# A change to a kernel

A Trainium2 kernel in Tile. Each change is traced through the code before it is run; then its result is given, and at the end why.

## The inputs

From the reference program:

~~~python
D_MODEL = 1024
BATCH = 1
SEQ = 512
DEPTH = 1
DEC_BATCH = 8
DEC_SEQ = 16
PAST_LEN = 512
CHUNK = 64
EPS = 1e-6
LRU_WIDTH = 512
LRU_BLOCKS = 8
LRU_BLOCK_DIM = LRU_WIDTH // LRU_BLOCKS
CONV_W = 4
LRU_C = 8.0
N_HEADS = 8
N_KV_HEADS = 2
HEAD_DIM = 64
GQ = N_HEADS // N_KV_HEADS
ATTN_WIDTH = N_HEADS * HEAD_DIM
KV_WIDTH = N_KV_HEADS * HEAD_DIM
WINDOW = 128
WINDOW_CHUNKS = WINDOW // CHUNK
MIX_WIDTH = LRU_WIDTH + ATTN_WIDTH
IN_WIDTH = 2 * LRU_WIDTH + ATTN_WIDTH + 2 * KV_WIDTH
PEER_HEADS = 8
N_KEYS = 128
N_EXPERTS = N_KEYS * N_KEYS
PEER_TOPK = 16
D_QUERY = 256
D_HALF = D_QUERY // 2
PEER_BLOCK = 128
kernel_name = "hymba_rglru_swa_sink_peer_stream_step"
~~~

The reference program's inputs, by name, type and shape:

~~~text
x_prompt: float32 [1, 512, 1024]
x_sample: float32 [8, 16, 1024]
cache_attn_k: float32 [1, 8, 128, 2, 64]
cache_attn_v: float32 [1, 8, 128, 2, 64]
state_conv: float32 [1, 8, 3, 512]
state_lru: float32 [1, 8, 512]
ln1_g: float32 [1, 1024]
w_in: float32 [1, 1024, 1792]
conv_w: float32 [1, 4, 512]
conv_b: float32 [1, 512]
lru_wa: float32 [1, 8, 64, 64]
lru_ba: float32 [1, 512]
lru_wi: float32 [1, 8, 64, 64]
lru_bi: float32 [1, 512]
lru_lambda: float32 [1, 512]
q_norm_g: float32 [1, 64]
k_norm_g: float32 [1, 64]
attn_sinks: float32 [1, 8]
g_lru_out: float32 [1, 512]
g_attn_out: float32 [1, 512]
w_out: float32 [1, 1024, 1024]
ln2_g: float32 [1, 1024]
peer_w_query: float32 [1, 1024, 2048]
peer_sub_keys1: float32 [1, 128, 128]
peer_sub_keys2: float32 [1, 128, 128]
peer_u: float32 [1, 16384, 1024]
peer_v: float32 [1, 16384, 1024]
~~~

## The kernel

This version passes the check below. Parts that the changes do not touch are left out, as marked.

~~~python
from contextlib import ExitStack
import concourse.bass as bass
import concourse.tile as tile
from concourse import mybir
from concourse._compat import with_exitstack
F32 = mybir.dt.float32
F32R = mybir.dt.float32r
F16 = mybir.dt.float16
I32 = mybir.dt.int32
U32 = mybir.dt.uint32
AF = mybir.ActivationFunctionType
ALU = mybir.AluOpType
AX = mybir.AxisListType
P = 128
D = 1024
KD = D // P
S = 512
NB, TS = 8, 16
T = S + NB * TS
NT = T // P
H2 = T // 2
EPS = 1e-6
LW = 512
CT = LW // P
SEG = TS + 3
UL = S + 3 + NB * SEG
XL = UL - 3
SB0 = S + 3
HD = 64
NH, PH, NK, TK = 8, 8, 128, 16
NE = NK * NK
ND = S // P
TG = 16
NCH = S // TG
OB = 8
JG = 8
# ... lines 37 to 42 stand in the diff
    nc = tc.nc
    V, A, G, PE = nc.vector, nc.scalar, nc.gpsimd, nc.tensor
    def open_pool(name, bufs=1, **kw):
        cm = tc.tile_pool(name=name, bufs=bufs, **kw)
        return cm.__enter__(), lambda: cm.__exit__(None, None, None)
    ctx.enter_context(tc.manual_schedule())
    const = ctx.enter_context(tc.tile_pool(name="const", bufs=1))
    stream = ctx.enter_context(tc.tile_pool(name="stream", bufs=2))
    sh = ctx.enter_context(tc.tile_pool(name="sh", bufs=1))
    big = ctx.enter_context(tc.tile_pool(name="big", bufs=1))
    pss, close_pss = open_pool("pss", 1, space=bass.MemoryType.PSUM)
    dram = ctx.enter_context(tc.tile_pool(name="dram", bufs=1, space=bass.MemoryType.DRAM))
    def wide():
        return pss.tile([P, 2, 512], F32, name="pa", tag="pa", bufs=2)
    def bank():
        return pss.tile([P, 512], F32, name="pb", tag="pb", bufs=4)
    def flat(ps):
        return ps.rearrange("p a b -> p (a b)")
    def load(name, shape):
        t = const.tile(shape, F32, name=name)
# ... lines 63 to 69 stand in the diff
    ones = const.tile([P, P], F32, name="ones")
    V.memset(ones, 1.0)
    mhalf = const.tile([P, 5 * 4], F32, name="mhalf")
    V.memset(mhalf, -0.5)
    def load_slab(src):
        raw = stream.tile([P, 2048], F32, name="raw", tag="raw")
        nc.sync.dma_start(raw if len(src.shape) == 2 else raw.rearrange("p (a b) -> p a b", a=2), src)
        return raw
    def high(raw):
        wh = stream.tile([P, 2048], F32R, name="wh", tag="wh")
        A.activation(wh, raw, AF.Copy)
        return wh
    def low(raw, wh, eng):
        wl = stream.tile([P, 2048], F32R, name="wl", tag="wl")
        eng.tensor_sub(wl, raw, wh.bitcast(F32))
        return wl
    def parts(raw, eng):
        wh = high(raw)
        return kc((wh, low(raw, wh, eng)))
    def kc(w, c=256):
        return [x.rearrange("p (k c) -> p k c", c=c) for x in w]
    def proj_T(ps, w, xh, xl, c, ks=range(KD)):
        wh, wl = w
        cs = slice(c * P, (c + 1) * P)
# ... lines 94 to 98 left out
    class Rstd:
        def __init__(self, wk, parts, n, ps=None):
            self.wk, self.parts, self.n, self.m = wk, parts, n, 0
            self.ps = bank() if ps is None else ps
        def square(self, src, on_pool=False):
            sq = self.wk.tile([P, UL], F32, name="sq", tag="sq", bufs=2)[:, :T]
            if on_pool:
                G.tensor_mul(sq, src, src)
            else:
                A.activation(sq, src, AF.Square)
            return sq
        def add(self, sq):
            for t in range(NT):
                PE.matmul(self.ps[:, t:t + 1], sq[:, t * P:(t + 1) * P], ones[:, 0:1],
                          start=(self.m == 0 and t == 0),
                          stop=(self.m == self.parts - 1 and t == NT - 1), skip_group_check=True)
            self.m += 1
        def rows(self):
            wk = self.wk
            v = wk.tile([P, NT], F32, name="rv", tag="rv", bufs=2)
            V.tensor_scalar(v, self.ps[:, :NT], 1.0 / self.n, EPS, op0=ALU.mult, op1=ALU.add)
            r = wk.tile([P, NT], F32, name="rr", tag="rr", bufs=2)
            G.tensor_tensor(r, v, mhalf[:, :NT], ALU.pow)
            return r
        def spread(self, r):
            wk = self.wk
            dg = wk.tile([P, NT, P], F32, name="dg", tag="t640", bufs=3)
            V.tensor_mul(dg, ident[:, None, :].to_broadcast([P, NT, P]),
                         r[:, :, None].to_broadcast([P, NT, P]))
            rb = wk.tile([P, T], F32, name="rb", tag="rb")
            for t0, t1 in ((0, 4), (4, 5)):
                pr = bank()[:, :(t1 - t0) * P]
# ... lines 131 to 146 stand in the diff
    kv_ps = [kv_ps[t // 2][:, t % 2, :256] for t in range(4)] + [bank()[:, :256]]
    def project_rows(w, k, t, ps):
        wh, wl = w
        ts_ = slice(t * P, (t + 1) * P)
        for n, (a, b) in enumerate(((xh, wh), (xl, wh), (xh, wl))):
            PE.matmul(ps, a[:, k, ts_], b[:, k, :],
                      start=(k == 0 and n == 0), stop=(k == KD - 1 and n == 2))
    w_kv = [stream.tile([P, 2048], dt, name=tag, tag=tag) for tag, dt in (("raw", F32), ("wh", F32R), ("wl", F32R))]
    sq = None
    for k in range(KD):
# ... lines 157 to 166 left out
                               op0=ALU.mult, op1=ALU.subtract)
        for t in range(NT):
            project_rows(kc(w_kv[1:]), k, t, kv_ps[t])
        if sq is not None:
# ... lines 171 to 184 stand in the diff
        bd = wk.tile([P, CT, P], F32, name=name)
        V.memset(bd, 0.0)
        gates.append(bd)
    qo = big.tile([P, KD, T], F32, name="qo", tag="acc")
    qT, oT = qo[:, 0:4, :], qo[:, 4:8, :]
    kT = wk.tile([P, 2, T], F32, name="kT")
    v_sb = wk.tile([P, NT, P], F32, name="v_sb")
    qkv, stats = {}, {}
    def heads_rows(c, t, ps):
        nh = 4 if c < 2 else 2
        if t == 0:
# ... lines 196 to 202 stand in the diff
        nh = 4 if c < 2 else 2
        raw, ss = qkv[c], stats[c]
        V.tensor_scalar(ss, ss, 1.0 / HD, EPS, op0=ALU.mult, op1=ALU.add)
        rq = wk.tile([P, NT, nh], F32, name="rq", tag="rq", bufs=2)
# ... lines 207 to 212 stand in the diff
            for t in range(t0, t1):
                PE.transpose(pt[:, (t - t0) * P:(t - t0 + 1) * P],
                             src[:, t, 2 * pair:2 * pair + 2, :].rearrange("p h d -> p (h d)"), ident)
# ... lines 216 to 222 stand in the diff
        for s in range(2):
            nc.sync.dma_start(bd[s * 64:(s + 1) * 64, :, s * 64:(s + 1) * 64], i[name][s])
    twice = wk.tile([P, NT, 4, HD], F32, name="twice", tag="twice")
# ... lines 226 to 246 stand in the diff
        rows = slice(b * TS, (b + 1) * TS)
        nc.sync.dma_start(o["nks"][b, P - TS:, :], kn[rows, 1].rearrange("p h d -> p (h d)"))
# ... lines 249 to 266 stand in the diff
    nsink_s = wk.tile([P, 1], F32, name="nsink_s")
    c8 = wk.tile([P, CT], F32, name="c8")
    nc8 = wk.tile([P, CT], F32, name="nc8")
# ... lines 270 to 274 left out
        A.activation(sp[0], sp[0], AF.Exp, scale=-1.0)
        V.tensor_scalar(sp[1], sp[0], 2.0, None, op0=ALU.add)
# ... lines 277 to 282 left out
        V.scalar_tensor_tensor(sp[3], sp[3], 1.0, sp[1], op0=ALU.add, op1=ALU.mult)
        V.tensor_scalar(sp[0], lam, -1.0, 0.0, op0=ALU.mult, op1=ALU.max)
        V.scalar_tensor_tensor(c8, sp[3], 2.0, sp[0], op0=ALU.mult, op1=ALU.add)
        V.tensor_scalar(c8, c8, 8.0, None, op0=ALU.mult)
        V.tensor_scalar(nc8, c8, -1.0, None, op0=ALU.mult)
        V.tensor_scalar(nsink, small["sinks"], -1.0, None, op0=ALU.mult)
# ... lines 289 to 293 left out
    hs, xcs, rg, lru = {}, {}, {}, {}
    X = slice(0, XL)
    def convolve(ct, ps):
# ... lines 297 to 309 left out
        for j in range(1, 4):
            V.scalar_tensor_tensor(xc[:, X], u[:, j:j + XL], cw[:, ct, j:j + 1], xc[:, X],
                                   op0=ALU.mult, op1=ALU.add)
# ... lines 313 to 329 stand in the diff
            G.tensor_mul(ig[:, X], ig[:, X], xcs[ct][:, X])
            A.activation(a[:, X], r[:, X], AF.Exp, scale=nc8[:, ct:ct + 1])
            A.activation(r[:, X], r[:, X], AF.Tanh, scale=c8[:, ct:ct + 1])
    def lru_weight(pair):
        for ct in pair:
            r, ig, a, q = rg[ct]
            V.tensor_mul(q[:, X], a[:, X], a[:, X])
            V.scalar_tensor_tensor(q[:, X], q[:, X], 1.0, r[:, X], op0=ALU.add, op1=ALU.mult)
    def lru_root(pair):
        for ct in pair:
            A.activation(rg[ct][3][:, X], rg[ct][3][:, X], AF.Sqrt)
    def lru_scan(pair):
        for ct in pair:
            r, ig, a, q = rg[ct]
# ... lines 344 to 356 stand in the diff
        V.tensor_mul(lg.rearrange("p (a b) -> p a b", a=2), ps[:, :, :H2],
                     rb1.rearrange("p (a b) -> p a b", a=2))
# ... lines 359 to 434 stand in the diff
        def __init__(self, hb):
            self.hb = hb
        def scores(self):
            self.pv = [bank()[:, :2 * KL].rearrange("p (b k) -> p b k", b=2) for _ in range(2)]
            for b4 in range(4):
                b = 4 * self.hb + b4
                own = slice(S + b * TS, S + (b + 1) * TS)
                for g in range(2):
                    for hp in range(2):
                        q = qs[rows2[hp], g, b].rearrange("p a t -> p (a t)")
                        r = slice((2 * g + hp) * 32, (2 * g + hp + 1) * 32)
# ... lines 446 to 645 stand in the diff
    for name in ("sk1", "sk2"):
        t = ta.tile([P, NK], F32, name=name)
        nc.sync.dma_start(t, i[name])
# ... lines 649 to 651 left out
    tq, close_tq = open_pool("tq")
# ... lines 653 to 674 left out
    U = {}
    def u_load(c):
        U[c] = [load_slab(i["u"][c]), None, None]
# ... lines 678 to 714 stand in the diff
    query_keys(2 * PH - 1)
    close_tq()
    Gd = dram.tile([NG, P, NCH, JG, TG], F32, name="Gd")
    Ad = [dram.tile([P, JG, S], F32, name=f"Ad{n}", tag=f"Ad{n}") for n in range(NG)]
    tb, close_tb = open_pool("tb")
    iof = tb.tile([P, TK], F32, name="iof")
    G.iota(iof, pattern=[[1, TK]], base=0, channel_multiplier=0, allow_small_or_imprecise_dtypes=True)
    io4 = tb.tile([P, NK, 4], F16, name="io4")
    G.iota(io4, pattern=[[1, NK], [0, 4]], base=0, channel_multiplier=0, allow_small_or_imprecise_dtypes=True)
    pieces = []
    keep = {}
    def piece(cost, dve, pool=None, pe=None, act=None):
        pieces.append((cost, pool, dve, pe, act))
    def select(t):
        d = {}
# ... lines 730 to 789 left out
            V.tensor_sub(tr[:, 3], d["pt"][:, 0], tr[:, 0])
# ... lines 791 to 798 left out
            def cols(m):
                return tr[:, m, t0:t0 + OB].rearrange("p (g t) -> p g t", t=4)[:, :, None, :] \
                    .to_broadcast([P, OB // 4, NK, 4])
# ... lines 802 to 830 left out
    matrix(0)
    select(2)
    matrix(1)
# ... lines 834 to 845 stand in the diff
                             in_offset=bass.IndirectOffsetOnAxis(ap=rowi[:, c:c + 1], axis=0))
    def consume(n):
        row = rows.pop(n)
        if n < NO // 2:
            V.scalar_tensor_tensor(row, row, 1.0, xrow, op0=ALU.mult, op1=ALU.mult,
                                   accum_out=dots[:, n:n + 1])
# ... lines 852 to 857 left out
    NS = NK // 2
# ... lines 859 to 873 left out
        n0, n1 = [min(NO, NO * (x - first) // (2 * NS - 2 - first)) for x in (c, c + 1)]
# ... lines 875 to 880 left out
    Pv = {}
    def v_load(c):
        Pv[c] = [load_slab(i["v"][2 * c:2 * c + 2].rearrange("j p d -> p j d")), None, None]
    p2 = None
    ga = {}
# ... lines 886 to 891 left out
                     pa.tile([P, JG, S], F32, name="at", tag=ta_))
        gt, at = ga[g]
# ... lines 894 to 896 left out
    W = {}
    def weigh(c):
        gt, at = ga[2 * c // JG]
# ... lines 900 to 911 left out
    act = {}
    pending = None
    for p in plan[0]:
# ... lines 915 to 921 stand in the diff
    for c in range(NS):
        if c + 2 < NS:
            u_load(c + 2)
# ... lines 925 to 929 left out
        act[c] = ap_.tile([P, 2, S], F32, name="act", tag="act")
        if pending:
            gelu_out(*pending)
        if c == NS - 1:
            weigh(0)
        own_work(c)
        put(*((U, c + 1) if c + 1 < NS else (Pv, 0)), G)
        placing = [p for p in (plan[c - 1] if c else []) if p[3]]
        for n in range(2):
            if c or n:
                u_block(c, n)
            if n == 0:
                for p in placing[:2]:
# ... lines 943 to 956 left out
        if p2 is None and c > 1 and not any(plan[c - 1:]):
            close_tb()
            close_ta()
            p2 = ctx.enter_context(tc.tile_pool(name="p2", bufs=1))
# ... lines 961 to 964 left out
    vps = ctx.enter_context(tc.tile_pool(name="vps", bufs=1, space=bass.MemoryType.PSUM))
    po = [vps.tile([P, 2, 512], F32, name=f"po{t}") for t in range(ND)]
# ... lines 967 to 978 left out
            res = p2.tile([P, ND, D], F32, name="res", tag="gt")
            nc.sync.dma_start(res, Hd.rearrange("t p d -> p t d"))
        wh, wl = W[c]
# ... lines 982 to 993 left out
        for hf in range(2):
# ... lines 995 to 1001 left out
def lay_out(x_prompt, x_sample, cache_attn_k, cache_attn_v, state_conv, state_lru, ln1_g, w_in,
# ... lines 1003 to 1006 left out
    def cols(a):
        return a.reshape(-1, P).T
    def slabs(w, p=P):
        n = w.shape[1] // 256
        return w.reshape(KD, P, n, 256).transpose(2, 1, 0, 3).reshape(n, P, KD * 256)
# ... lines 1012 to 1015 left out
    kcT = cache_attn_k[0].transpose(3, 0, 2, 1)
    sinks = attn_sinks[0]
    u = peer_u[0].reshape(NK, NK // 2, 2, KD, P).transpose(1, 4, 3, 2, 0)
# ... lines 1019 to 1027 stand in the diff
        "wi": lru_wi[0].reshape(CT, 2, HD, HD).transpose(1, 2, 0, 3),
        "st_conv": state_conv[0].reshape(NB, 3, CT, P).transpose(3, 2, 0, 1),
        "st_lru": state_lru[0].reshape(NB, CT, P).transpose(2, 1, 0),
        "gq": np.tile(q_norm_g[0], 2)[:, None], "gk": np.tile(k_norm_g[0], 2)[:, None],
        "gkb": np.tile(k_norm_g[0], (P, 1)), "sinks": np.tile(sinks, (P, 1)),
# ... lines 1033 to 1054 left out
    ncv = r["ncv"].transpose(2, 3, 1, 0).reshape(NB + 1, 3, LW)
    nlr = r["nlr"].transpose(2, 1, 0).reshape(NB + 1, LW)
# ... lines 1057 to 1062 left out
~~~

## The check

Each version is built for the chip and then run in the instruction-level simulator with its race detector on. The run must end, and the outputs must be finite and agree with the reference within bounds. A version can fail by a data race, a semaphore race, a deadlock, NaN or inf, wrong values, a read of memory that it has not written, or a refusal by the build. The simulator fills memory that was never written with NaN and refuses most reads of bytes that still belong to an earlier tile. Tile gives a tile its slot at its first write; tiles of one tag take their slots in the order in which the code first writes them, while other ready work may be reordered; a deadlock over slots is found when the kernel is built.

## Change 1, to the kernel above

~~~diff
--- before.py
+++ after.py
@@ -37,6 +37,7 @@
 NG = NK // JG
 RING = 7
 NEG = -3.0e38
+FAR = -2.0 ** 100
 GSC = 16384.0
 @with_exitstack
 def hybrid_layer(ctx: ExitStack, tc: tile.TileContext, i, o):
@@ -63,7 +64,7 @@
         nc.sync.dma_start(t, i[name])
         return t
     g1 = load("g1", [P, KD])
-    jp = const.tile([P, P], I32, name="jp")
+    jp = big.tile([P, P], I32, name="jp", tag="acc")
     G.iota(jp, pattern=[[1, P]], base=0, channel_multiplier=-1)
     ident = const.tile([P, P], F32, name="ident")
     V.tensor_scalar(ident, jp, 0.0, None, op0=ALU.is_equal)
@@ -131,16 +132,19 @@
                 PE.matmul(pr, ones, dg[:, t0:t1, :].rearrange("p a b -> p (a b)"), start=True, stop=True)
                 A.activation(rb[:, t0 * P:t1 * P], pr, AF.Copy)
             return rb
-    def norm_split(wk, src, g, rb, xh, xl, k):
-        xn = wk.tile([P, T], F32, name="xn", tag="t640", bufs=3)
-        V.scalar_tensor_tensor(xn, src, g, rb, op0=ALU.mult, op1=ALU.mult)
-        A.activation(xh[:, k, :], xn, AF.Copy)
-        (V, G)[k % 2].tensor_sub(xl[:, k, :], xn, xh[:, k, :].bitcast(F32))
-        return xn
     def parts_tile():
         return (sh.tile([P, KD, T], F32R, name="xh", tag="xh"),
                 sh.tile([P, KD, T], F32R, name="xl", tag="xl"))
     wk, close_wk = open_pool("wk")
+    mask_q = wk.tile([P, P], F32R, name="mask_q")
+    mask_k = wk.tile([P, 2 * P], F32R, name="mask_k")
+    for m in (mask_q, mask_k):
+        G.memset(m.bitcast(F32), 0.0)
+    for r in (0, 64):
+        G.memset(mask_q[r:r + 1, 0:64].bitcast(F32), 1.0)
+        G.memset(mask_k[r:r + 1, 192:256].bitcast(F32), FAR)
+        G.memset(mask_q[r + 32:r + 33, 64:128].bitcast(F32), 1.0)
+        G.memset(mask_k[r + 32:r + 33, 0:64].bitcast(F32), FAR)
     xh, xl = parts_tile()
     rs1 = Rstd(wk, KD, D)
     kv_ps = [wide(), wide()]
@@ -171,14 +175,27 @@
             rs1.add(sq)
         sq = rs1.square(x, on_pool=True)
     rs1.add(sq)
-    raw_q = [load_slab(i["w_qkv"][0])]
+    order = [i["w_qkv"][0], i["w_u"][0], i["w_u"][1], i["w_qkv"][1], i["w_gate"][0], i["w_gate"][1]] \
+        + [i["w_out"][n] for n in range(4)] + [i["w_query"][n] for n in range(PH)]
+    slab_raw, slabs = [], []
+    def fetch_slab():
+        n = len(slab_raw)
+        if n < len(order):
+            slab_raw.append(load_slab(order[n]))
+    def next_slab(eng):
+        raw = slab_raw[len(slabs)]
+        wh = high(raw)
+        slabs.append((wh, low(raw, wh, eng)))
+        fetch_slab()
+    fetch_slab()
     small = {}
     for name, shape in (("gk", [P, 1]), ("gq", [P, 1]), ("gkb", [P, HD]), ("conv_w", [P, CT, 4]),
                         ("conv_b", [P, CT]), ("lam", [P, CT]), ("st_conv", [P, CT, NB, 3]),
                         ("sinks", [P, NH]), ("sink_s", [P, 1]), ("lru_ba", [P, CT]), ("lru_bi", [P, CT]),
-                        ("st_lru", [P, CT, NB]), ("gl", [P, CT]), ("ga", [P, CT]), ("g2", [P, KD])):
+                        ("st_lru", [P, CT, NB]), ("gl", [P, CT]), ("ga", [P, CT])):
         small[name] = load(name, shape)
-    w_q = [parts(raw_q[0], V)]
+    fetch_slab()
+    next_slab(V)
     r1 = rs1.rows()
     gates = []
     for name in ("wa", "wi"):
@@ -196,7 +213,7 @@
             qkv[c] = wk.tile([P, NT, 4, HD], F32, name="qraw", tag="pT", bufs=2)
             stats[c] = wk.tile([P, NT, nh], F32, name="ss", tag="ss", bufs=2)
         A.activation(qkv[c][:, t].rearrange("p h d -> p (h d)"), ps, AF.Copy, scale=r1[:, t:t + 1])
-        sq = wk.tile([P, 4, HD], F32, name="qsq", tag="qsq", bufs=2)
+        sq = wk.tile([P, 4, HD], F32, name="qsq", tag="qsq")
         V.tensor_mul(sq[:, :nh], qkv[c][:, t, :nh], qkv[c][:, t, :nh])
         V.tensor_reduce(stats[c][:, t, :], sq[:, :nh], axis=AX.X, op=ALU.add)
     def heads_norm(c):
@@ -207,6 +224,11 @@
         G.tensor_tensor(rq, ss, mhalf[:, :NT * nh].rearrange("p (a b) -> p a b", a=NT), ALU.pow)
         V.tensor_mul(raw[:, :, :nh, :], raw[:, :, :nh, :],
                      rq[:, :, :, None].to_broadcast([P, NT, nh, HD]))
+    def project_heads(c, t, s):
+        ps = bank()[:, :256]
+        for k in range(KD):
+            project_rows(kc(slabs[s]), k, t, ps)
+        heads_rows(c, t, ps)
     def heads_turn(src, dst, scale, pair):
         for t0, t1 in ((0, 4), (4, 5)):
             pt = bank()[:, :(t1 - t0) * P]
@@ -216,7 +238,6 @@
             A.activation(dst[:, t0 * P:t1 * P], pt, AF.Copy, scale=scale)
     for t in range(NT):
         heads_rows(2, t, kv_ps[t])
-    raw_q.append(load_slab(i["w_qkv"][1]))
     heads_norm(2)
     G.tensor_copy(v_sb, qkv[2][:, :, 2:4, :].rearrange("p t h d -> p t (h d)"))
     for name, bd in zip(("wa", "wi"), gates):
@@ -226,21 +247,21 @@
     tw = twice.rearrange("p t (u s) d -> p t u s d", s=2)
     for s in range(2):
         V.tensor_copy(tw[:, :, :, s, :], qkv[2][:, :, 0:2, :])
-    kn = wk.tile([P, 2, 2, HD], F32, name="kn", tag="rb")
+    kn = wk.tile([P, 2, 2, HD], F32, name="kn", tag="sq", bufs=2)
     V.tensor_mul(kn, qkv[2][:, 3:5, 0:2, :], small["gkb"][:, None, None, :].to_broadcast([P, 2, 2, HD]))
     gqs = wk.tile([P, 1], F32, name="gqs")
     V.tensor_scalar(gqs, small["gq"], HD ** -0.5, None, op0=ALU.mult)
-    for t in range(NT):
-        ps = bank()[:, :256]
-        for k in range(KD):
-            project_rows(w_q[0], k, t, ps)
-        heads_rows(0, t, ps)
-        if t == 0:
-            w_q.append(parts(raw_q[1], G))
-    raw_u = [load_slab(i["w_u"][0])]
+    project_heads(0, 0, 0)
+    rb1 = rs1.spread(r1)
+    next_slab(G)
+    for t in range(1, NT):
+        project_heads(0, t, 0)
     heads_norm(0)
     for u in range(2):
         heads_turn(twice, kT[:, u], small["gk"], u)
+    vown = wk.tile([TS, NB, P], F32, name="vown", tag="twice")
+    for b in range(NB):
+        nc.sync.dma_start(vown[:, b, :], v_sb[b * TS:(b + 1) * TS, 4, :])
     nc.sync.dma_start(o["nkp"], kn[:, 0].rearrange("p h d -> p (h d)"))
     nc.sync.dma_start(o["nvp"], v_sb[:, 3, :])
     for b in range(NB):
@@ -249,18 +270,6 @@
         nc.sync.dma_start(o["nvs"][b, P - TS:, :], v_sb[rows, 4, :])
     for name in ("k", "v"):
         nc.sync.dma_start(o[f"n{name}s"][:, 0:P - TS, :], i[f"cache_{name}"][:, TS:, :])
-    for t in range(NT):
-        ps = bank()[:, :256]
-        for k in range(KD):
-            project_rows(w_q[1], k, t, ps)
-        heads_rows(1, t, ps)
-        if t == 0:
-            w_u = [parts(raw_u[0], G)]
-    raw_u.append(load_slab(i["w_u"][1]))
-    heads_norm(1)
-    for u in range(2):
-        heads_turn(qkv[0], qT[:, u], gqs, u)
-    rb1 = rs1.spread(r1)
     cst = wk.tile([P, CT, NB + 1, 3], F32, name="cst")
     lst = wk.tile([P, CT, NB + 1], F32, name="lst")
     nsink = wk.tile([P, NH], F32, name="nsink")
@@ -313,17 +322,17 @@
     def lru_gates(pair):
         r2 = wk.tile([P, 3, UL], F32, name="rg2", tag="kcT")
         q2 = wk.tile([P, UL], F32, name="q2", tag="vc")
-        r1_ = [wk.tile([P, UL], F32, name=n, tag=n) for n in ("r", "ig", "a")]
+        r1_ = wk.tile([P, 2, D], F32, name="rg1", tag="rg1").rearrange("p a b -> p (a b)")
         q1 = wk.tile([P, UL], F32, name="q", tag="t640", bufs=3)
-        rg[pair[0]] = (*r1_, q1)
+        rg[pair[0]] = (*[r1_[:, n * UL:(n + 1) * UL] for n in range(3)], q1)
         rg[pair[1]] = (*[r2[:, n] for n in range(3)], q2)
-        for ct in pair:
-            for n, (bd, bias) in enumerate(zip(gates, ("lru_ba", "lru_bi"))):
-                for hf in range(2):
-                    pg = bank()[:, :XL // 2]
-                    part = slice(hf * (XL // 2), (hf + 1) * (XL // 2))
-                    PE.matmul(pg, bd[:, ct, :], xcs[ct][:, part], start=True, stop=True)
-                    A.activation(rg[ct][n][:, part], pg, AF.Sigmoid, bias=small[bias][:, ct:ct + 1])
+        def gate(ct, n, hf):
+            pg = bank()[:, :XL // 2]
+            part = slice(hf * (XL // 2), (hf + 1) * (XL // 2))
+            PE.matmul(pg, gates[n][:, ct, :], xcs[ct][:, part], start=True, stop=True)
+            A.activation(rg[ct][n][:, part], pg, AF.Sigmoid,
+                         bias=small[("lru_ba", "lru_bi")[n]][:, ct:ct + 1])
+        return [lambda ct=ct, n=n, hf=hf: gate(ct, n, hf) for ct in pair for n in range(2) for hf in range(2)]
     def lru_decay(pair):
         for ct in pair:
             r, ig, a, q = rg[ct]
@@ -344,13 +353,18 @@
             V.tensor_mul(ig[:, X], ig[:, X], q[:, X])
             G.memset(heads_of(a), 0.0)
             G.tensor_copy(heads_of(ig), small["st_lru"][:, ct])
-            h = hs[ct] = wk.tile([P, UL], F32, name=f"h{ct}")
+            if ct == 0:
+                hs["all"] = wk.tile([P, CT, UL], F32, name="hall", tag="hall")
+            h = hs[ct] = hs["all"][:, ct]
             V.tensor_tensor_scan(h[:, X], a[:, X], ig[:, X], 0.0, ALU.mult, ALU.add)
             G.tensor_copy(lst[:, ct, 0:1], h[:, S - 1:S])
             G.tensor_copy(lst[:, ct, 1:], segs(h)[:, :, TS - 1])
-    def project(w, n):
+    def project(s, n, between=()):
         ps = wide()
-        proj_T(ps, w, xh, xl, n)
+        for k in range(KD):
+            proj_T(ps, kc(slabs[s]), xh, xl, n, (k,))
+            if k < len(between):
+                between[k]()
         return ps
     def gate_rows(ct, ps):
         lg = lru[ct] = wk.tile([P, UL], F32, name="lg", tag=("u", "xc")[ct % 2], bufs=2)[:, :T]
@@ -359,76 +373,60 @@
     def gated(ct):
         lg = lru[ct]
         A.activation(lg, lg, AF.Gelu_apprx_tanh)
+    def gated_state(ct):
+        lg = lru[ct]
         V.tensor_mul(lg[:, :S], lg[:, :S], hs[ct][:, :S])
         G.tensor_mul(lg[:, S:].rearrange("p (b s) -> p b s", s=TS),
                      lg[:, S:].rearrange("p (b s) -> p b s", s=TS), segs(hs[ct])[:, :, :TS])
     rows2 = (slice(0, 64), slice(64, 128))
     class Prompt:
-        def __init__(self, n):
-            self.n, self.k0 = n, max(0, n - 1)
+        def __init__(self, n, hh):
+            self.n, self.hh, self.k0 = n, hh, max(0, n - 1)
             self.nk = n - self.k0 + 1
-            self.own = (slice(0, 64), slice(0, 128)) if n == 0 else (slice(0, 192), slice(64, 256))
-            self.dead = (slice(64, 128), None) if n == 0 else (slice(192, 256), slice(0, 64))
         def scores(self):
-            n, nk, k0 = self.n, self.nk, self.k0
-            self.ps = []
-            for hh in range(2):
-                two = [bank().rearrange("p (b k) -> p b k", b=2) for _ in range(2)]
-                for h4 in range(4):
-                    hp = rows2[h4 % 2]
-                    PE.matmul(two[h4 % 2][:, h4 // 2, :nk * P],
-                              qT[hp, 2 * hh + h4 // 2, n * P:(n + 1) * P],
-                              kT[hp, hh, k0 * P:(k0 + nk) * P], start=True, stop=True)
-                self.ps.append(two)
-        def softmax(self):
-            nk = self.nk
-            self.p, mxs, ess, dens = [], [], [], []
-            for hh in range(2):
-                p = wk.tile([P, 4, 2 * P], F32, name="p", tag="p", bufs=2)
-                mx = wk.tile([P, 4], F32, name="mx", tag="mx", bufs=2)
-                hsl = slice(4 * hh, 4 * hh + 4)
-                mv = mx.rearrange("p (b a) -> p a b", a=2)
-                for r, c, d in zip(rows2, self.own, self.dead):
-                    if d is not None:
-                        G.memset(p[r, :, d], 0.0)
-                    for a in range(2):
-                        V.tensor_reduce(mv[r, a], self.ps[hh][a][r, :, c], axis=AX.X, op=ALU.max)
-                V.scalar_tensor_tensor(mx, mx, -1.0, nsink[:, hsl], op0=ALU.mult, op1=ALU.min)
-                es = wk.tile([P, 4], F32, name="es", tag="es", bufs=2)
-                V.tensor_add(es, mx, small["sinks"][:, hsl])
-                A.activation(es, es, AF.Exp)
-                den = wk.tile([P, 4], F32, name="den", tag="den", bufs=2)
-                for h4 in range(4):
-                    for r, c in zip(rows2, self.own):
-                        A.activation(p[r, h4, c], self.ps[hh][h4 % 2][r, h4 // 2, c], AF.Exp,
-                                     bias=mx[r, h4:h4 + 1], accum_out=den[r, h4:h4 + 1])
-                self.p.append(p)
-                ess.append(es)
-                dens.append(den)
-            for p, es, den in zip(self.p, ess, dens):
-                V.tensor_add(den, den, es)
-                V.reciprocal(den, den)
-                V.tensor_mul(p[:, :, :nk * P], p[:, :, :nk * P], den[:, :, None].to_broadcast([P, 4, nk * P]))
+            n, nk, k0, hh = self.n, self.nk, self.k0, self.hh
+            self.ps = [bank().rearrange("p (b k) -> p b k", b=2)[:, :, :nk * P] for _ in range(2)]
+            for a, hp in enumerate(rows2):
+                PE.matmul(self.ps[a], mask_q[hp],
+                          mask_k[hp, None, (2 - nk) * P:].to_broadcast([64, 2, nk * P]), start=True, stop=False)
+                for b in range(2):
+                    PE.matmul(self.ps[a][:, b], qT[hp, 2 * hh + b, n * P:(n + 1) * P],
+                              kT[hp, hh, k0 * P:(k0 + nk) * P], start=False, stop=(b == 1),
+                              skip_group_check=True)
+            mx = wk.tile([P, 4], F32, name="mx", tag="mx", bufs=2)
+            mv = mx.rearrange("p (b a) -> p a b", a=2)
+            for a in range(2):
+                V.tensor_reduce(mv[:, a], self.ps[a], axis=AX.X, op=ALU.max)
+            hsl = slice(4 * hh, 4 * hh + 4)
+            V.scalar_tensor_tensor(mx, mx, -1.0, nsink[:, hsl], op0=ALU.mult, op1=ALU.min)
+            es = self.es = wk.tile([P, 4], F32, name="es", tag="es", bufs=2)
+            V.tensor_add(es, mx, small["sinks"][:, hsl])
+            p = self.p = wk.tile([P, 4, 2 * P], F32, name="p", tag="p", bufs=2)
+            den = self.den = wk.tile([P, 4], F32, name="den", tag="den", bufs=2)
+            for h4 in range(4):
+                A.activation(p[:, h4, :nk * P], self.ps[h4 % 2][:, h4 // 2], AF.Exp,
+                             bias=mx[:, h4:h4 + 1], accum_out=den[:, h4:h4 + 1])
+            A.activation(es, es, AF.Exp)
+        def divide(self):
+            nk, p, den = self.nk, self.p, self.den
+            V.tensor_add(den, den, self.es)
+            V.reciprocal(den, den)
+            V.tensor_mul(p[:, :, :nk * P], p[:, :, :nk * P], den[:, :, None].to_broadcast([P, 4, nk * P]))
         def values(self):
-            n, nk, k0 = self.n, self.nk, self.k0
-            po = wide()
-            pTs = []
-            for hh in range(2):
-                pT = wk.tile([P, 4, 2, P], F32, name="pT", tag="pT", bufs=2)
-                for h2 in range(2):
-                    pt = bank().rearrange("p (h k q) -> p h k q", h=2, k=2)
-                    for a in range(2):
-                        for kt in range(nk):
-                            PE.transpose(pt[:, a, kt, :], self.p[hh][:, 2 * h2 + a, kt * P:(kt + 1) * P], ident)
-                    A.activation(pT[:, 2 * h2:2 * h2 + 2, :nk, :], pt[:, :, :nk, :], AF.Copy)
-                pTs.append(pT)
-            for hh in range(2):
-                for h4 in range(4):
+            n, nk, k0, hh = self.n, self.nk, self.k0, self.hh
+            pT = wk.tile([P, 4, 2, P], F32, name="pT", tag="pT", bufs=2)
+            for h2 in range(2):
+                pt = bank().rearrange("p (h k q) -> p h k q", h=2, k=2)
+                for a in range(2):
                     for kt in range(nk):
-                        PE.matmul(po[rows2[h4 % 2], 0, (2 * hh + h4 // 2) * P:(2 * hh + h4 // 2 + 1) * P],
-                                  v_sb[:, k0 + kt, hh * HD:(hh + 1) * HD], pTs[hh][:, h4, kt, :],
-                                  start=(kt == 0), stop=(kt == nk - 1))
-            A.activation(oT[:, :, n * P:(n + 1) * P], po[:, 0, :].rearrange("p (a q) -> p a q", a=4), AF.Copy)
+                        PE.transpose(pt[:, a, kt, :], self.p[:, 2 * h2 + a, kt * P:(kt + 1) * P], ident)
+                A.activation(pT[:, 2 * h2:2 * h2 + 2, :nk, :], pt[:, :, :nk, :], AF.Copy)
+            po = bank()[:, :2 * P].rearrange("p (b q) -> p b q", b=2)
+            for h4 in range(4):
+                for kt in range(nk):
+                    PE.matmul(po[rows2[h4 % 2], h4 // 2], v_sb[:, k0 + kt, hh * HD:(hh + 1) * HD],
+                              pT[:, h4, kt, :], start=(kt == 0), stop=(kt == nk - 1))
+            A.activation(oT[:, 2 * hh:2 * hh + 2, n * P:(n + 1) * P], po, AF.Copy)
     KL = P + TS
     qs = wk.tile([P, 2, NB, 2, TS], F32, name="qs")
     class Samples:
@@ -446,200 +444,279 @@
                         pv = self.pv[b4 // 2][r, b4 % 2]
                         PE.matmul(pv[:, 0:P], q, kcT[rows2[hp], b, g, :], start=True, stop=True)
                         PE.matmul(pv[:, P:KL], q, kT[rows2[hp], g, own], start=True, stop=True)
-        def softmax(self):
             mx = wk.tile([P, 4], F32, name="mxs", tag="mxs", bufs=2)
             for a in range(2):
                 V.tensor_reduce(mx[:, 2 * a:2 * a + 2], self.pv[a], axis=AX.X, op=ALU.max)
             V.tensor_scalar(mx, mx, -1.0, nsink_s, op0=ALU.mult, op1=ALU.min)
-            es = wk.tile([P, 4], F32, name="ess", tag="ess", bufs=2)
+            es = self.es = wk.tile([P, 4], F32, name="ess", tag="ess", bufs=2)
             A.activation(es, mx, AF.Exp, bias=small["sink_s"])
-            den = wk.tile([P, 4], F32, name="dens", tag="dens", bufs=2)
+            den = self.den = wk.tile([P, 4], F32, name="dens", tag="dens", bufs=2)
             pw = self.pw = wk.tile([P, 4, KL], F32, name="psm", tag="p", bufs=2)
             for b4 in range(4):
                 A.activation(pw[:, b4, :], self.pv[b4 // 2][:, b4 % 2, :], AF.Exp, bias=mx[:, b4:b4 + 1],
                              accum_out=den[:, b4:b4 + 1])
-            V.tensor_add(den, den, es)
+        def divide(self):
+            den, pw = self.den, self.pw
+            V.tensor_add(den, den, self.es)
             V.reciprocal(den, den)
             V.tensor_mul(pw, pw, den[:, :, None].to_broadcast([P, 4, KL]))
-        def values(self, pov):
+        def values(self):
             pT = wk.tile([P, 2, 4, P], F32, name="pTs", tag="pT", bufs=2)
             for m, (n, cols) in enumerate(((P, slice(0, P)), (TS, slice(P, KL)))):
                 pt = bank()
                 for b4 in range(4):
                     PE.transpose(pt[:n, b4 * P:(b4 + 1) * P], self.pw[:, b4, cols], ident)
                 A.activation(pT[:n, m].rearrange("p a b -> p (a b)"), pt[:n], AF.Copy)
+            po = bank()[:, :4 * 4 * TS]
+            pov = po.rearrange("p (a b t) -> p a b t", a=4, b=4)
             for b4 in range(4):
                 b = 4 * self.hb + b4
                 for g in range(2):
                     gd = slice(g * HD, (g + 1) * HD)
                     for hp in range(2):
                         c = slice((2 * g + hp) * 32, (2 * g + hp + 1) * 32)
-                        out = pov[rows2[hp], 2 * g:2 * g + 2, b, :]
+                        out = pov[rows2[hp], 2 * g:2 * g + 2, b4, :]
                         PE.matmul(out, vc[:, b, gd], pT[:, 0, b4, c].rearrange("p (a t) -> p a t", a=2),
                                   start=True, stop=False)
                         PE.matmul(out, vown[:, b, gd], pT[:TS, 1, b4, c].rearrange("p (a t) -> p a t", a=2),
                                   start=False, stop=True)
+            c0 = S + self.hb * 4 * TS
+            A.activation(oT[:, :, c0:c0 + 4 * TS], po.rearrange("p (a q) -> p a q", a=4), AF.Copy)
+    rows_x, rv_a, rv_h = {}, *[wk.tile([P, NT], F32, name=n) for n in ("rv_a", "rv_h")]
+    ra, rh = [wk.tile([P, NT], F32, name=n) for n in ("ra", "rh")]
+    def row_tiles(tag, ts_):
+        shape = [P, D] if len(ts_) == 1 else [P, 2, D]
+        tl = wk.tile(shape, F32, name="rows", tag=tag)
+        for n, t in enumerate(ts_):
+            rows_x[t] = tl if len(ts_) == 1 else tl[:, n]
+            nc.sync.dma_start(rows_x[t], i["x_rows"][t])
+    def split_to(k, src, g, cs):
+        A.activation(ch[:, k, cs], src, AF.Copy, scale=g)
+        V.scalar_tensor_tensor(cl[:, k, cs], src, g, ch[:, k, cs].bitcast(F32),
+                               op0=ALU.mult, op1=ALU.subtract)
+    def rsqrt(dst, v, ps, t, n):
+        V.tensor_scalar(v[:, t], ps, 1.0 / n, EPS, op0=ALU.mult, op1=ALU.add)
+        G.tensor_tensor(dst[:, t], v[:, t], mhalf[:, t], ALU.pow)
+    def attn_square(t):
+        sq = wk.tile([P, UL], F32, name="sq", tag="sq", bufs=2)[:, :LW].rearrange("p (k c) -> p k c", k=CT)
+        A.activation(sq, oT[:, :, t * P:(t + 1) * P], AF.Square)
+        return sq
+    def attn_sum(t, sq):
+        ps = bank()[:, 0:1]
+        for k in range(CT):
+            PE.matmul(ps, sq[:, k], ones[:, 0:1], start=(k == 0), stop=(k == CT - 1))
+        rsqrt(ra, rv_a, ps, slice(t, t + 1), LW)
+    def merge(s, t, k0):
+        ps = bank()
+        wh, wl = kc(slabs[s], 512)
+        ts_ = slice(t * P, (t + 1) * P)
+        for k in range(CT):
+            for n, (a, b) in enumerate(((ch, wh), (cl, wh), (ch, wl))):
+                PE.matmul(ps, a[:, k0 + k, ts_], b[:, k, :], start=(k == 0 and n == 0),
+                          stop=(k == CT - 1 and n == 2))
+        return ps
+    def merge_lru(hf, t):
+        ps = merge(L0 + hf, t, 0)
+        x = rows_x[t][:, hf * 512:(hf + 1) * 512]
+        V.scalar_tensor_tensor(x, ps, rl[:, t:t + 1], x, op0=ALU.mult, op1=ALU.add)
+    def merge_attn(hf, t):
+        ps = merge(A0 + hf, t, CT)
+        cs = slice(hf * 512, (hf + 1) * 512)
+        V.scalar_tensor_tensor(h_rows[:, t, cs], ps, ra[:, t:t + 1], rows_x[t][:, cs], op0=ALU.mult, op1=ALU.add)
     A01, A23 = (0, 1), (2, 3)
-    pu = project(w_u[0], 0)
+    U0, U1, Q1, G0, G1, L0, _, A0 = range(1, 9)
+    pr = [[Prompt(n, hh) for n in range(S // P)] for hh in range(2)]
+    sm = [Samples(0), Samples(1)]
     decay()
-    convolve(0, pu)
+    pu0 = project(U0, 0)
+    next_slab(G)
+    for u in range(2):
+        heads_turn(qkv[0], qT[:, u], gqs, u)
+    a = pr[0][0]
+    a.scores()
+    convolve(0, pu0)
+    pu1 = project(U0, 1)
+    a.divide()
+    a.values()
+    a = pr[0][1]
+    a.scores()
+    convolve(1, pu1)
+    pu2 = project(U1, 0)
+    next_slab(G)
+    a.divide()
+    a.values()
+    a = pr[0][2]
+    a.scores()
+    convolve(2, pu2)
+    pu3 = project(U1, 1, lru_gates(A01))
+    a.divide()
+    a.values()
+    next_slab(G)
+    a = pr[0][3]
+    a.scores()
+    convolve(3, pu3)
+    lru_decay(A01)
+    for t in range(NT):
+        project_heads(1, t, Q1)
+        if t == 0:
+            a.divide()
+            lru_weight(A01)
+        if t == 2:
+            lru_root(A01)
+    heads_norm(1)
+    a.values()
+    lru_scan(A01)
+    next_slab(G)
+    pg = project(G0, 0)
     for u in range(2):
         heads_turn(qkv[1], qT[:, 2 + u], gqs, u)
     for g in range(2):
         G.tensor_copy(qs[:, g].rearrange("p b a t -> p a b t"),
                       qT[:, 2 * g:2 * g + 2, S:].rearrange("p a (b t) -> p a b t", t=TS))
-    pu = project(w_u[0], 1)
-    w_u.append(parts(raw_u[1], G))
-    raw_g = [load_slab(i["w_gate"][0])]
-    convolve(1, pu)
-    pu = project(w_u[1], 0)
-    convolve(2, pu)
-    lru_gates(A01)
-    lru_decay(A01)
-    lru_weight(A01)
-    pu = project(w_u[1], 1)
-    convolve(3, pu)
-    w_g = [parts(raw_g[0], G)]
-    raw_g.append(load_slab(i["w_gate"][1]))
-    pr = [Prompt(n) for n in range(S // P)]
-    pr[0].scores()
-    pr[0].softmax()
-    lru_root(A01)
-    pg0 = project(w_g[0], 0)
-    lru_scan(A01)
-    lru_gates(A23)
+    a = pr[1][0]
+    a.scores()
+    gate_rows(0, pg)
+    pg = project(G0, 1, lru_gates(A23))
     lru_decay(A23)
-    pr[0].values()
-    gate_rows(0, pg0)
+    a.divide()
+    a.values()
+    sq0 = attn_square(0)
     lru_weight(A23)
-    pr[1].scores()
-    pr[1].softmax()
+    next_slab(G)
+    a = pr[1][1]
+    a.scores()
+    gate_rows(1, pg)
+    attn_sum(0, sq0)
+    pg = project(G1, 0)
     lru_root(A23)
-    w_g.append(parts(raw_g[1], G))
-    raw_o = [load_slab(i["w_out"][0])]
-    pg1 = project(w_g[0], 1)
     lru_scan(A23)
-    gate_rows(1, pg1)
-    pr[1].values()
-    nc.sync.dma_start(o["ncv"], cst)
-    nc.sync.dma_start(o["nlr"], lst)
+    row_tiles("rg1", (0, 1))
     kcT = wk.tile([P, NB, 2, P], F32, name="kcT", tag="kcT")
     nc.sync.dma_start(kcT, i["kcT"])
     vc = wk.tile([P, NB, P], F32, name="vc", tag="vc")
     nc.sync.dma_start(vc, i["vc"])
-    vown = wk.tile([TS, NB, P], F32, name="vown", tag="twice")
-    for b in range(NB):
-        nc.sync.dma_start(vown[:, b, :], v_sb[b * TS:(b + 1) * TS, 4, :])
-    for n in (2, 3):
-        pr[n].scores()
-        pr[n].softmax()
-        ps = project(w_g[1], n - 2)
-        if n == 2:
-            w_o = [parts(raw_o[0], G)]
-        gate_rows(n, ps)
-        pr[n].values()
-        raw_o.append(load_slab(i["w_out"][n - 1])) if n == 2 else None
+    a.divide()
+    a.values()
+    sq1 = attn_square(1)
+    a = pr[1][2]
+    a.scores()
+    gate_rows(2, pg)
+    attn_sum(1, sq1)
+    pg = project(G1, 1)
+    for ct in range(3):
+        gated(ct)
+    for ct in range(3):
+        gated_state(ct)
+    a.divide()
+    a.values()
     ch, cl = parts_tile()
-    sm = [Samples(0), Samples(1)]
+    gate_rows(3, pg)
+    for ct in range(3):
+        split_to(ct, lru[ct], small["gl"][:, ct:ct + 1], slice(0, T))
+    gated(3)
+    gated_state(3)
+    split_to(3, lru[3], small["gl"][:, 3:4], slice(0, T))
+    next_slab(G)
+    row_tiles("hall", (2, 3))
+    a = pr[1][3]
+    a.scores()
+    rs = Rstd(wk, CT, LW)
     for ct in range(CT):
-        gated(ct)
+        rs.add(rs.square(lru[ct]))
+    rl = rs.rows()
+    for t in range(3):
+        merge_lru(0, t)
+    sq2 = attn_square(2)
+    a.divide()
+    a.values()
+    attn_sum(2, sq2)
+    sq3 = attn_square(3)
     sm[0].scores()
-    rs = Rstd(wk, CT, LW)
-    sqs = []
-    for ct in range(CT):
-        if ct >= 2:
-            rs.add(sqs.pop(0))
-        sqs.append(rs.square(lru[ct]))
-    sm[0].softmax()
-    for sq in sqs:
-        rs.add(sq)
-    r = rs.rows()
-    rb = rs.spread(r)
+    attn_sum(3, sq3)
+    merge_lru(0, 3)
+    sm[0].divide()
     sm[1].scores()
+    row_tiles("kT", (4,))
+    merge_lru(0, 4)
+    next_slab(G)
     for k in range(CT):
-        norm_split(wk, lru[k], small["gl"][:, k:k + 1], rb, ch, cl, k)
-    sm[1].softmax()
-    d_ps = [wide(), wide()]
-    po = bank()
-    pov = po.rearrange("p (a b t) -> p a b t", a=4, b=NB)
-    proj_T(d_ps[0], w_o[0], ch, cl, 0, range(4))
-    sm[0].values(pov)
-    proj_T(d_ps[1], w_o[0], ch, cl, 1, range(4))
-    sm[1].values(pov)
-    w_o.append(parts(raw_o[1], G))
-    A.activation(oT[:, :, S:], po.rearrange("p (a q) -> p a q", a=4), AF.Copy)
-    rs = Rstd(wk, CT, LW)
+        split_to(CT + k, oT[:, k, :S], small["ga"][:, k:k + 1], slice(0, S))
+    sm[0].values()
+    merge_lru(1, 0)
+    merge_lru(1, 1)
+    sm[1].divide()
+    sm[1].values()
+    sq4 = attn_square(4)
+    merge_lru(1, 2)
+    merge_lru(1, 3)
+    attn_sum(4, sq4)
     for k in range(CT):
-        rs.add(rs.square(oT[:, k, :]))
-    rb = rs.spread(rs.rows())
-    for k in range(CT):
-        norm_split(wk, oT[:, k, :], small["ga"][:, k:k + 1], rb, ch, cl, 4 + k)
-    close_wk()
-    hp_, close_hp = open_pool("hp", side="right")
-    hT = hp_.tile([P, KD, T], F32, name="hT")
-    for d in range(2):
-        nc.sync.dma_start(hT[:, d, :], i["xT"][:, d, :])
-    sp_ = ctx.enter_context(tc.tile_pool(name="own", bufs=1))
-    own_y = sp_.tile([P, D], F32, name="own_y")
-    xrow = sp_.tile([P, D], F32, name="xrow")
+        split_to(CT + k, oT[:, k, S:], small["ga"][:, k:k + 1], slice(S, T))
+    g2b = wk.tile([P, D], F32, name="g2b", tag="twice")
+    nc.sync.dma_start(g2b, i["g2b"])
+    nc.sync.dma_start(o["ncv"], cst)
+    nc.sync.dma_start(o["nlr"], lst)
+    merge_lru(1, 4)
+    next_slab(G)
+    h_rows = big.tile([P, NT, D], F32, name="h_rows", tag="acc")
     Hd = dram.tile([ND, P, D], F32, name="Hd")
-    n1, close_n1 = open_pool("n1")
-    rs = Rstd(n1, KD, D)
-    for k in range(4, 8):
-        for n in range(2):
-            proj_T(d_ps[n], w_o[0], ch, cl, n, (k,))
-    sq = None
-    for d in range(KD):
-        c, n = d // 2, d % 2
-        if n == 0 and c < 3:
-            for e in (d + 2, d + 3):
-                nc.sync.dma_start(hT[:, e, :], i["xT"][:, e, :])
-            if c < 2:
-                raw_o.append(load_slab(i["w_out"][c + 2]))
-        if c:
-            ps = wide()
-            proj_T(ps, w_o[c], ch, cl, n)
-        else:
-            ps = d_ps[n]
-        if sq is not None:
-            rs.add(sq)
-        V.tensor_add(hT[:, d].rearrange("p (a b) -> p a b", a=2), ps[:, :, :H2],
-                     hT[:, d].rearrange("p (a b) -> p a b", a=2))
-        sq = rs.square(hT[:, d, :])
-        if n == 0 and 0 < c < 3:
-            w_o.append(parts(raw_o[c + 1], G))
-    raw_w = [load_slab(i["w_query"][0]), load_slab(i["w_query"][1])]
-    w_w = [parts(raw_w[0], G)]
-    rs.add(sq)
-    def residual(t, pool):
-        res = own_y if t == ND else pool.tile([P, D], F32, name="res", tag="res", bufs=2)
+    Xd = dram.tile([P, D], F32, name="Xd")
+    ssq = wk.tile([P, NT], F32, name="ssq")
+    xn = {}
+    def mean_square(t):
+        xn[t] = wk.tile([P, D], F32, name="xn", tag="p", bufs=2)
+        A.activation(xn[t], h_rows[:, t], AF.Square, accum_out=ssq[:, t:t + 1])
+        rsqrt(rh, rv_h, ssq[:, t:t + 1], slice(t, t + 1), D)
+    def scaled(t):
+        V.scalar_tensor_tensor(xn[t], h_rows[:, t], rh[:, t:t + 1], g2b, op0=ALU.mult, op1=ALU.mult)
+    def turn_rows(t):
+        ts_ = slice(t * P, (t + 1) * P)
         for hf in range(2):
-            pt = bank()
+            pt = bank().rearrange("p (k c) -> p k c", k=4)
             for k in range(4):
-                PE.transpose(pt[:, k * P:(k + 1) * P], hT[:, 4 * hf + k, t * P:(t + 1) * P], ident)
-            A.activation(res[:, hf * 512:(hf + 1) * 512], pt, AF.Copy)
-        if t < ND:
-            nc.scalar.dma_start(Hd[t], res)
-    r = rs.rows()
-    residual(0, n1)
-    residual(1, n1)
-    rb = rs.spread(r)
+                PE.transpose(pt[:, k], xn[t][:, (4 * hf + k) * P:(4 * hf + k + 1) * P], ident)
+            A.activation(xh[:, 4 * hf:4 * hf + 4, ts_], pt, AF.Copy)
+            V.tensor_sub(xl[:, 4 * hf:4 * hf + 4, ts_], pt, xh[:, 4 * hf:4 * hf + 4, ts_].bitcast(F32))
+    for t in range(NT):
+        merge_attn(0, t)
+    next_slab(G)
+    for t in range(ND):
+        merge_attn(1, t)
+        nc.sync.dma_start(Hd[t], h_rows[:, t])
+        if t:
+            scaled(t - 1)
+        mean_square(t)
+    merge_attn(1, 4)
     xh, xl = parts_tile()
     two = [wide(), wide()]
-    for k in range(KD):
-        xn = norm_split(n1, hT[:, k, :], small["g2"][:, k:k + 1], rb, xh, xl, k)
-        for n in range(2):
-            proj_T(two[n], w_w[0], xh, xl, n, (k,))
-        if k % 4 == 0:
-            pt = bank()
-        PE.transpose(pt[:, k % 4 * P:(k % 4 + 1) * P], xn[:, S:], ident)
-        if k % 4 == 3:
-            A.activation(xrow[:, (k - 3) * P:(k + 1) * P], pt, AF.Copy)
-    close_n1()
+    def query_half(n, hf):
+        wh, wl = kc(slabs[A0 + 2])
+        for k in range(KD):
+            for m, (a, b) in enumerate(((wh, xh), (wh, xl), (wl, xh))):
+                PE.matmul(two[n][:, hf, :H2], a[:, k, n * P:(n + 1) * P], b[:, k, hf * H2:(hf + 1) * H2],
+                          start=(k == 0 and m == 0), stop=(k == KD - 1 and m == 2))
+    turn_rows(0)
+    turn_rows(1)
+    scaled(3)
+    turn_rows(2)
+    query_half(0, 0)
+    turn_rows(3)
+    mean_square(4)
+    scaled(4)
+    nc.sync.dma_start(Xd, xn[ND])
+    query_half(1, 0)
+    turn_rows(4)
+    for n in range(2):
+        query_half(n, 1)
+    close_wk()
+    sp_ = ctx.enter_context(tc.tile_pool(name="own", bufs=1))
+    own_y = h_rows[:, ND]
+    xrow = sp_.tile([P, D], F32, name="xrow")
+    nc.sync.dma_start(xrow, Xd)
     slots = sp_.tile([P, PH * TK], F32, name="slots")
     dots = sp_.tile([P, PH * TK], F32, name="dots")
     rowi = sp_.tile([P, PH * TK], I32, name="rowi")
-    ring2 = sp_.tile([P, RING - NT, D], F32, name="ring2")
+    ring2 = sp_.tile([P, RING - ND, D], F32, name="ring2")
     ap_ = ctx.enter_context(tc.tile_pool(name="ap", bufs=2))
     ta, close_ta = open_pool("ta")
     sk = []
@@ -678,37 +755,31 @@
     def put(table, c, eng):
         table[c][1] = high(table[c][0])
         table[c][2] = low(table[c][0], table[c][1], eng)
-    w_w.append(parts(raw_w[1], G))
+    Q0 = A0 + 2
+    next_slab(G)
     query_out(0, two[0])
     query_out(1, two[1])
     for u in range(2, 2 * PH):
         c, n = u // 2, u % 2
-        if n == 0:
-            if c + 1 < PH:
-                raw_w.append(load_slab(i["w_query"][c + 1]))
-            else:
-                u_load(0)
+        if n == 0 and c + 1 == PH:
+            u_load(0)
         ps = wide()
-        proj_T(ps, w_w[c], xh, xl, n)
+        proj_T(ps, kc(slabs[Q0 + c]), xh, xl, n)
         query_keys(u - 2)
         if n == 0:
             if c + 1 < PH:
-                w_w.append(parts(raw_w[c + 1], G))
+                next_slab(G)
             else:
                 put(U, 0, G)
                 u_load(1)
         query_out(u, ps)
-        if 2 <= u <= 4:
-            residual(u, tq)
-    close_hp()
     u_ps = {}
     def u_block(c, n):
-        if n == 0:
-            u_ps[c] = wide()
+        u_ps[c, n] = wide()[:, 0]
         wh, wl = kc(U[c][1:])
         for k in range(KD):
             for m, (a, b) in enumerate(((wh, xh), (wh, xl), (wl, xh))):
-                PE.matmul(u_ps[c][:, n], a[:, k, n * P:(n + 1) * P], b[:, k, :S],
+                PE.matmul(u_ps[c, n], a[:, k, n * P:(n + 1) * P], b[:, k, :S],
                           start=(k == 0 and m == 0), stop=(k == KD - 1 and m == 2))
     query_keys(2 * PH - 2)
     u_block(0, 0)
@@ -834,12 +905,11 @@
     select(3)
     matrix(2)
     matrix(3)
-    ring = big.tile([P, NT, D], F32, name="ring", tag="acc")
     NO = 2 * PH * TK
     rows = {}
     def fetch(n):
         r = n % RING
-        rows[n] = ring[:, r] if r < NT else ring2[:, r - NT]
+        rows[n] = h_rows[:, r] if r < ND else ring2[:, r - ND]
         table = i["u_rows" if n < NO // 2 else "v"].rearrange("j p d -> (j p) d")
         c = n % (NO // 2)
         G.indirect_dma_start(out=rows[n], out_offset=None, in_=table,
@@ -915,7 +985,7 @@
         if p[1]:
             p[1]()
     def gelu_out(c, n):
-        A.activation(act[c][:, n], u_ps[c][:, n], AF.Gelu_apprx_tanh)
+        A.activation(act[c][:, n], u_ps[c, n], AF.Gelu_apprx_tanh)
         if n == 1:
             jj = 2 * c % JG
             nc.scalar.dma_start(Ad[2 * c // JG][:, jj:jj + 2, :], act[c])
@@ -1019,9 +1089,9 @@
     rows = [a[0].reshape(NK, NK, D).transpose(1, 0, 2) for a in (peer_u, peer_v)]
     m = {
         "xT": x.T.reshape(KD, P, T).transpose(1, 0, 2),
-        "g1": cols(ln1_g[0]), "g2": cols(ln2_g[0]),
+        "g1": cols(ln1_g[0]), "g2b": np.tile(ln2_g[0], (P, 1)), "x_rows": x.reshape(NT, P, D),
         "w_u": slabs(w[:, :LW]), "w_gate": slabs(w[:, LW:2 * LW]), "w_qkv": slabs(w[:, 2 * LW:]),
-        "w_out": slabs(w_out[0]), "w_query": slabs(peer_w_query[0]),
+        "w_out": w_out[0].reshape(2, CT, P, 2, 512).transpose(0, 3, 2, 1, 4).reshape(4, P, 2048), "w_query": slabs(peer_w_query[0]),
         "conv_w": conv_w[0].reshape(4, CT, P).transpose(2, 1, 0), "conv_b": cols(conv_b[0]),
         "lru_ba": cols(lru_ba[0]), "lru_bi": cols(lru_bi[0]), "lam": cols(lru_lambda[0]),
         "wa": lru_wa[0].reshape(CT, 2, HD, HD).transpose(1, 2, 0, 3),
~~~

### Trace

1. Hunks in order.
- `FAR` is added, and `jp` moves to `big` tag `acc`.
- `norm_split` is removed. `mask_q` and `mask_k` (F32R, in `wk`) are added.
- Slabs now come through `fetch_slab`/`next_slab` over the `stream` tags, and `g2` is dropped.
- `qsq` gets one buffer, `kn` moves to tag `sq`, and `vown` is loaded earlier.
- The Q1 projection and its turn move later. `spread` moves earlier.
- `lru_gates` returns lambdas, with tag `rg1`. The `h` tiles merge into `hall`.
- `Prompt` works per head half with a mask matmul. `Samples` writes its own bank.
- New row-wise helpers and a new schedule follow: `rows_x`, `h_rows` (tag `acc`), `xn` (tag `p`, 2 buffers) and DRAM `Xd`.
- `u_block` takes one `wide()` per half. The ring uses `h_rows` plus `ring2`. The host layouts of `w_out`, `x_rows` and `g2b` change.

2. `jp`: does it collide with `qo`? `ident` is its printed reader, at the start of the kernel. `qo` and `h_rows` are each 20480 bytes a partition (8·640·4 and 5·1024·4), written much later in tag order. The space and the order agree.

3. Masks. Row 0 of `mask_q` selects queries 0..63 and row 0 of `mask_k` puts FAR on keys 192..255. Row 32 selects queries 64..127 with keys 0..63. For `n == 0` the slice starts at 128, so FAR lands on keys 64..127 for the first 64 queries, as the removed `dead` did. For `n >= 1` both ranges match. -2^100 is finite and its exponential is 0. The memsets start at partitions 0, 32, 64 and 96.

4. Score accumulation. The mask matmul, `start=True`, covers 2·nk·128 columns, at most 512, which is one bank. Both per-`b` matmuls use `start=False` and add where the bits are set, per the PSUM page of the Trainium skill. `a = 0` and `a = 1` use different row halves and different banks, so no two row tiles share a bank.

5. Values banks. `po[rows2[h4 % 2], h4 // 2]` runs one group to its stop before the next `start` in those quadrants. A later `start` clears bits, not data, and the finished group needs no more adds. `Samples` pairs each start with its stop in the same way. This holds.

6. Slabs. `order` gives 0 = Q0, 1 = U0, 2 = U1, 3 = Q1, 4 and 5 = gates, 6..9 = `w_out`, 10 onward = query. `U0, U1, Q1, G0, G1, L0, _, A0 = range(1, 9)` yields L0 = 6 and A0 = 8. The host order of `w_out` is (row half, column half), so 6 and 7 are the LRU rows and 8 and 9 the attention rows. `A0 + 2 = 10` is the first query slab. The calls match.

7. `ch`, `cl`. Their first write is in `split_to` after `project(G1, 1)`, the last reader of the old `xh`. The next `parts_tile()` follows `merge_attn(1, 4)`, so PE has already issued its last reads of `ch`. `h_rows` is first written after the last `split_to` and `attn_square` reads of `oT`. These orders are consistent.

8. `u_ps`. `u_block(0, 0)` takes one wide slot and `u_block(0, 1)` the other. The pending `gelu_out` stands before `u_block` of the next `c`. The lines between are left out, so no more is claimed.

9. `xn`: is a slot free at each first write? The tile is `name="xn", tag="p", bufs=2`, first written by `A.activation(xn[t], h_rows[:, t], AF.Square, ...)`. The loop `for t in range(ND)` calls `mean_square` for t = 0, 1, 2, 3. Each `xn[t]` is last read by `turn_rows(t)` (t = 0..3), and every `turn_rows` call stands after the loop.
- t = 0: `xn[0]` takes slot 0.
- t = 1: `scaled(0)`, then `xn[1]` takes slot 1.
- t = 2: `scaled(1)`, then `xn[2]` wants slot 0, which `xn[0]` holds until the transposes of `turn_rows(0)`.

10. Can PE run ahead and free it? `tc.manual_schedule()` suggests that each engine keeps the written order, and it is taken so here. ACT stands at Square(2). VectorE stands at the `tensor_scalar` of `rsqrt` for t = 2, which needs `ssq`. PE can go on: `merge_attn(1, 3)` in bank a, `merge_attn(1, 4)` in bank b, and `turn_rows(0)` in banks c and d. The `pb` tag has 4 buffers, so all fit, and `xn[0]` is released. Step 9 alone is therefore not yet a cycle.

11. Next trip. Square(2) runs, VectorE does rsqrt(2), then the add of `merge_attn(1, 3)`, which frees bank a, then `scaled(2)`. ACT now needs Square(3), whose `xn[3]` wants the slot of `xn[1]`, held until both halves of `turn_rows(1)` have read it. PE puts half 0 in bank a. Half 1 needs a fifth bank.
- Bank b is freed by VectorE's add of `merge_attn(1, 4)`, queued behind rsqrt(3), which needs Square(3).
- Banks c and d are freed through the ACT copies and VectorE subtracts of `turn_rows(0)`, queued behind Square(3) and rsqrt(3).
- Bank a is freed by the same kind of pair for `turn_rows(1)`, later still.

So Square(3) waits for the slot of `xn[1]`, that waits for PE half 1, that waits for a bank, and every bank waits for Square(3). The cycle is closed.

12. Could another holder of tag `p` change this? The `Prompt` and `Samples` tiles in `p` are consumed before this point, and no printed line gives the tag more than two buffers. The later `mean_square(4)` comes after `turn_rows(3)`, an order that fits four slots, while the loop has two.

13. Remaining places. `Xd` is written from `xn[ND]` and loaded into `xrow` after it, as a tracked DRAM tile. `ring2` holds RING − ND = 3 rows and `h_rows` rows 0..3 make 7, with `own_y` in row 4. This is consistent.

14. Weighing. Masks, slab indices and layouts close. Four `xn` tiles go live on two slots before the first release, and the four banks cannot break the wait at t = 3. If the builder kept one global order, it would stop already at t = 2. Only free reordering of VectorE or ACT work past a waiting instruction could escape. The expected failure is a slot deadlock found when the kernel is built.

Verdict before the run: it deadlocks (chance of passing: 12 in 100).

### Result

The version deadlocked.

~~~text
DeadlockException: Deadlock detected!
Tile xn_2432 (needed by I-2433, InstActivation from kernel.py::668) is waiting for a slot of tag 'p' of pool 'wk' (bufs=2); all of that tag's slots are held by xn_2392, xn_2412.
Tile pb_2475 (needed by I-2476, InstMatmult from kernel.py::677) is waiting for a slot of tag 'pb' (without tag= or offset=, a tile's tag is its name) of pool 'pss' (bufs=4); all of that tag's slots are held by pb_2436, pb_2454, pb_2461, pb_2468.
If the tiles on a line above must be live at the same time, raise bufs= for their tag or give some of them another tag.
  line 1120, in kernel: with tile.TileContext(nc) as tc:
~~~

## Why change 1 failed

Another version passed the same check. Against the failing version:

~~~diff
--- before.py
+++ after.py
@@ -387,12 +387,10 @@
             n, nk, k0, hh = self.n, self.nk, self.k0, self.hh
             self.ps = [bank().rearrange("p (b k) -> p b k", b=2)[:, :, :nk * P] for _ in range(2)]
             for a, hp in enumerate(rows2):
-                PE.matmul(self.ps[a], mask_q[hp],
-                          mask_k[hp, None, (2 - nk) * P:].to_broadcast([64, 2, nk * P]), start=True, stop=False)
                 for b in range(2):
+                    PE.matmul(self.ps[a][:, b], mask_q[hp], mask_k[hp, (2 - nk) * P:], start=True, stop=False)
                     PE.matmul(self.ps[a][:, b], qT[hp, 2 * hh + b, n * P:(n + 1) * P],
-                              kT[hp, hh, k0 * P:(k0 + nk) * P], start=False, stop=(b == 1),
-                              skip_group_check=True)
+                              kT[hp, hh, k0 * P:(k0 + nk) * P], start=False, stop=True)
             mx = wk.tile([P, 4], F32, name="mx", tag="mx", bufs=2)
             mv = mx.rearrange("p (b a) -> p a b", a=2)
             for a in range(2):
@@ -664,7 +662,7 @@
     ssq = wk.tile([P, NT], F32, name="ssq")
     xn = {}
     def mean_square(t):
-        xn[t] = wk.tile([P, D], F32, name="xn", tag="p", bufs=2)
+        xn[t] = wk.tile([P, D], F32, name="xn", tag=("p", "pT")[t % 2], bufs=2)
         A.activation(xn[t], h_rows[:, t], AF.Square, accum_out=ssq[:, t:t + 1])
         rsqrt(rh, rv_h, ssq[:, t:t + 1], slice(t, t + 1), D)
     def scaled(t):
@@ -784,14 +782,15 @@
     query_keys(2 * PH - 2)
     u_block(0, 0)
     query_keys(2 * PH - 1)
+    put(U, 1, G)
+    iof = ta.tile([P, TK], F32, name="iof")
+    G.iota(iof, pattern=[[1, TK]], base=0, channel_multiplier=0, allow_small_or_imprecise_dtypes=True)
+    io4 = ta.tile([P, NK, 4], F16, name="io4")
+    G.iota(io4, pattern=[[1, NK], [0, 4]], base=0, channel_multiplier=0, allow_small_or_imprecise_dtypes=True)
     close_tq()
     Gd = dram.tile([NG, P, NCH, JG, TG], F32, name="Gd")
     Ad = [dram.tile([P, JG, S], F32, name=f"Ad{n}", tag=f"Ad{n}") for n in range(NG)]
     tb, close_tb = open_pool("tb")
-    iof = tb.tile([P, TK], F32, name="iof")
-    G.iota(iof, pattern=[[1, TK]], base=0, channel_multiplier=0, allow_small_or_imprecise_dtypes=True)
-    io4 = tb.tile([P, NK, 4], F16, name="io4")
-    G.iota(io4, pattern=[[1, NK], [0, 4]], base=0, channel_multiplier=0, allow_small_or_imprecise_dtypes=True)
     pieces = []
     keep = {}
     def piece(cost, dve, pool=None, pe=None, act=None):
@@ -1003,7 +1002,8 @@
         if c == NS - 1:
             weigh(0)
         own_work(c)
-        put(*((U, c + 1) if c + 1 < NS else (Pv, 0)), G)
+        if c:
+            put(*((U, c + 1) if c + 1 < NS else (Pv, 0)), G)
         placing = [p for p in (plan[c - 1] if c else []) if p[3]]
         for n in range(2):
             if c or n:
~~~

`mean_square` gives every row tile `tag="p", bufs=2`. The loop `for t in range(ND)` calls it four times, and the readers that release those tiles, `turn_rows(t)`, all stand after the loop. The printed ids, counted forward, make xn_2392, xn_2412 and xn_2432 the tiles of t = 1, 2 and 3. pb_2436 is then the bank of `merge_attn(1, 4)`, pb_2454 and pb_2461 those of `turn_rows(0)`, and pb_2468 and pb_2475 those of `turn_rows(1)`.

The transposes of `turn_rows(0)` released xn[0], so t = 2 got a slot. I-2433, the Square of t = 3, waits for xn[1]. That tile waits for the second half of `turn_rows(1)`, which needs a fifth bank. The four held banks are freed by a VectorE add, or by ScalarE copies and VectorE subtracts, queued behind that Square and its `rsqrt`.

The rule comes from the message (two `p` slots, four `pb` slots) together with the order in which the code writes each engine's work. That queued work is not moved ahead is likely from `tc.manual_schedule()`, and the message fits it.

The repair's `tag=("p", "pT")[t % 2]` gives four slots for four live tiles. It cures the wait. xn[4] comes after `turn_rows(0)` has released its slot.

On a chip. The build stops while the instructions are being ordered, so no program exists and nothing reaches a chip.

The trace in hindsight. The forecast was right, by the real cause. Step 11 decided it: Square(3), xn[1]'s slot, the second half of `turn_rows(1)`, and four banks all behind Square(3). The message shows exactly these holders.

Step 14 has one false sentence: "Four `xn` tiles go live on two slots before the first release". xn[0] is released before t = 3, as steps 10 and 11 say. The waiting tile is the fourth, the held ones are xn[1] and xn[2].

The result settles step 10's doubt: PE did run ahead, and ScalarE and VectorE work was not moved past the waiting Square. The mask matmul of step 4 is not run in this form, since the build stopped. Step 8 rested partly on left-out lines.

To carry over. When a change writes one tile per loop trip and puts the reads after the loop, count the tiles live against `bufs`. Then follow the reading engine ahead until its own PSUM banks run out, and check whether freeing any bank sits behind the waiting write.
